# A change to a kernel

A Trainium2 kernel in Tile. Each change is traced through the code before it is run; then its result is given, and at the end why.

## The inputs

From the reference program:

~~~python
D_MODEL = 1024
BATCH = 1
SEQ = 256
DEPTH = 1
HEAD_DIM = 64
SWA_Q_HEADS = 8
SWA_KV_HEADS = 2
SWA_GROUP = SWA_Q_HEADS // SWA_KV_HEADS
WINDOW = 128
FOX_HEADS = 4
MLA_HEADS = 4
MLA_Q_RANK = 256
MLA_KV_RANK = 128
MLA_NOPE_DIM = 64
MLA_ROPE_DIM = 32
MLA_V_DIM = 64
ROPE_THETA = 10000.0
REL_BUCKETS = 32
REL_MAX_DIST = 128
D_FF = 2816
CONV_WIDTH = 3
Q_BLOCK = 128
EPS = 1e-6
NEG_INF = -1e30
SWA_WIDTH = SWA_Q_HEADS * HEAD_DIM
FOX_WIDTH = FOX_HEADS * HEAD_DIM
MLA_WIDTH = MLA_HEADS * MLA_V_DIM
MIX_WIDTH = SWA_WIDTH + FOX_WIDTH + MLA_WIDTH
SWA_COLS = (SWA_Q_HEADS + 2 * SWA_KV_HEADS) * HEAD_DIM
FOX_COLS = 3 * FOX_HEADS * HEAD_DIM + FOX_HEADS
MLA_COLS = MLA_Q_RANK + MLA_KV_RANK + MLA_ROPE_DIM
IN_COLS = SWA_COLS + FOX_COLS + MLA_COLS
MLA_QK_DIM = MLA_NOPE_DIM + MLA_ROPE_DIM
GLA_HEADS = 4
GLA_DK = 64
GLA_DV = 128
GLA_KEY_W = GLA_HEADS * GLA_DK
GLA_VAL_W = GLA_HEADS * GLA_DV
GLA_GATE_RANK = 16
GLA_GATE_NORMALIZER = 16.0
GLA_CHUNK = 64
def setup_inputs(seed=0):
    out = dict(first_inputs(seed))
    for name, value in second_inputs(seed + 1).items():
        if name != "x":
            out[name + "_2"] = value
    return out
def setup_inputs(seed=0):
    import zlib
    import numpy as np
    out = dict(_drawn_inputs(seed))
    spreads = {}
    factors = {'swa_sinks': 3.383,
     'b_alpha_2': 4.084,
     'gla_norm_g_2': 3.243,
     'pool_scale_2': 3.422,
     'b_router_group_2': 17.685,
     'b_router_expert_2': 27.131,
     'norm2_g_2': 2.881}
    for name, (base, spread) in spreads.items():
        noise = np.random.default_rng([zlib.crc32(name.encode()), seed]).standard_normal(out[name].shape)
        drawn = base * np.exp(spread * noise) if base else spread * noise
        out[name] = __import__('jax').numpy.asarray(drawn.astype(out[name].dtype))
    for name, factor in factors.items():
        out[name] = (out[name] * factor).astype(out[name].dtype)
    return out
~~~

## The kernel

This version passes the check below. Parts that the changes do not touch are left out, as marked.

~~~python
from contextlib import ExitStack, nullcontext
import numpy as np
import concourse.bass as bass
import concourse.tile as tile
from concourse import mybir
from concourse._compat import with_exitstack
F32 = mybir.dt.float32
F32R = mybir.dt.float32r
BF16 = mybir.dt.bfloat16
I32 = mybir.dt.int32
ACTF = mybir.ActivationFunctionType
ALU = mybir.AluOpType
# ... lines 13 to 18 left out
def constants():
# ... lines 20 to 34 left out
    oh = np.zeros((32, 384), f)
    ng = np.full((8, 384), NEG, f)
    for col in range(128, 256):
        oh[bucket[255 - col], col] = 1
        ng[:, col] = 0
    c["oh_rel"] = np.ascontiguousarray(np.roll(oh[:, ::-1], -1, 1))
# ... lines 41 to 58 left out
    for g, w in enumerate((2, 4, 8, 16)):
        for tt in range(256):
            lo = max(0, tt - w + 1)
            band[lo:tt + 1, g, tt] = f(1) / f(min(tt + 1, w))
            band[tt, g, tt] -= f(1)
# ... lines 64 to 78 left out
def emit(ctx, tc, I, C, out, dump=None, stop=None):
# ... lines 80 to 101 left out
    def queued():
        return tc.issue_after(line[0].ins) if line[0] else nullcontext()
# ... lines 104 to 119 left out
    def keep_warm(n, first=None):
        if n:
            b = bank()
            if first is not None:
                for _ in range(n):
                    mm(b[:, 0:128], first, first, True, True)
                return
            with tc.issue_after(last_mm[0].ins):
                for _ in range(n):
# ... lines 129 to 131 left out
    def tk(t):
        return slice(t * 128, (t + 1) * 128)
    plan, rings = [], []
    ready = {}
    free = [Slot(ring) for _ in range(NA)]
    def open_ring(st, n, **kw):
        i = len(rings)
        rings.append(i)
        p = st.enter_context(tc.tile_pool(name=f"ring{i}", bufs=n, **kw))
        free.extend(Slot(p) for _ in range(n))
        pump(n)
    def add_load(key, parts, second=(), keep=False):
        plan.append((key, parts, second, keep))
    def pump(n=1):
        rest = []
        for _ in range(n):
# ... lines 148 to 153 left out
            rest.append((key, second))
            while plan and plan[0][0] in ready:
                fill(*plan.pop(0)[:2])
        for r_ in rest:
            fill(*r_)
# ... lines 159 to 165 left out
    def drop(*keys):
        for k in keys:
            free.append(ready.pop(k)[1])
        pump(len(keys))
    turns, own, srcs = [0], [0], [spl, spl, spl, lent]
    def split(views, p=None):
        if p is None:
            p = srcs[turns[0] % len(srcs)]
            turns[0] += 1
        if p is lent:
# ... lines 176 to 179 left out
        else:
            i = own[0] % 3 if p is spl else ""
            own[0] += p is spl
            H, L = [p.tile([128, 1024], F32R, name="w" + q, tag=f"w{q}{i}") for q in "HL"]
        for f_, raw in views:
            hv, lv = f_(H), f_(L)
            act.activation(out=hv, in_=raw, func=ACTF.Copy)
            dve.tensor_tensor(out=lv, in0=raw, in1=hv.bitcast(F32), op=ALU.subtract)
# ... lines 188 to 190 left out
    def split_act(o, src, **kw):
        act.activation(out=o[0], in_=src, func=ACTF.Copy)
        last_low[0] = dve.tensor_tensor(out=o[1], in0=src, in1=o[0].bitcast(F32), op=ALU.subtract)
# ... lines 194 to 203 left out
    def feed(units, side=None, per=1, ahead=3):
        q = []
        n = 0
        for i in range(len(units)):
            while n < len(units) and n <= i + (ahead(i) if callable(ahead) else ahead):
                q.append(units[n][0]())
# ... lines 210 to 212 left out
    def step(side, n=1):
        if side is not None:
            for _ in range(n):
                if next(side, None) is None:
                    return
    def drain(side):
        for _ in side:
            pass
    def rr(*gens):
        gens = list(gens)
        while gens:
            for g_ in list(gens):
                if next(g_, None) is None:
# ... lines 226 to 231 left out
    def then(f):
        return lambda: None, lambda _: f()
# ... lines 234 to 244 left out
    def units_a(key, n, hT, evac, hold=False):
# ... lines 246 to 253 left out
        def mk(i, u):
# ... lines 255 to 259 left out
            def run(HL):
# ... lines 261 to 263 left out
                held.append((i, u, HL))
# ... lines 265 to 270 left out
    def units_rows(keys, aT, ys, tail, spare={}, mid=None, order=()):
        n = 2 * len(keys)
        held = []
        def one(c, t, HL, hfs, last):
            for hf in hfs:
                s_ = slice(hf * 512, (hf + 1) * 512)
                proj_a(ys[t][hf], (HL[0][:, s_], HL[1][:, s_]), aT(c, t), c == 0, last)
        def mk(c):
            def prep():
                HL = split([(lambda t: t[:, :], v3(take(keys[c // 2]), 2, 1024)[:, c % 2, :])],
                           spare.get(c))
# ... lines 282 to 284 left out
            def run(HL):
                one(c, 0, HL, (0, 1), c == n - 1)
                held.append((c, HL))
                if mid and c == n - 1:
                    mid()
                if c < n - tail or c == n - 1:
                    HLs = dict(held)
                    for o_ in c == n - 1 and order or [(c_, (0, 1), c_ == n - 1) for c_, _ in held]:
                        if callable(o_):
                            o_()
                        else:
                            one(o_[0], 1, HLs[o_[0]], o_[1], o_[2])
# ... lines 297 to 299 left out
    last_pow, last_sq, last_v = [None], [None], [None]
# ... lines 301 to 307 left out
    def diag_rows(o, r, n):
        dve.tensor_tensor(out=o, in0=ident[:, None, :].to_broadcast([128, n, 128]),
                          in1=r[:, 0:n, None].to_broadcast([128, n, 128]), op=ALU.mult)
    def rstd_halves(h0, h1, dve_half, by_sqrt=False):
        s = sm.tile([128, 2], F32, name="ssq", tag="ssq")
        j = yp.tile([128, 512], BF16, name="junk", tag="junk")
        act.activation(out=j, in_=h0, func=ACTF.Square, scale=1.0 / 32, accum_out=s[:, 0:1])
# ... lines 315 to 317 left out
        else:
            last_sq[0] = act.activation(out=j, in_=h1, func=ACTF.Square, scale=1.0 / 32, accum_out=s[:, 1:2])
# ... lines 320 to 323 left out
        if by_sqrt:
            act.activation(out=r[:, 1:2], in_=v[:, 0:1], func=ACTF.Sqrt)
            dve.reciprocal(r[:, 2:3], r[:, 1:2])
# ... lines 327 to 347 left out
    def first_norm(t):
        h0, h1 = x[:, t, 0:512], x[:, t, 512:1024]
        r = rstd_halves(h0, h1, t == 0, True)
        for q in range(2):
# ... lines 352 to 356 left out
            for i in range(4):
                k = 4 * q + i
                act.mul(hT[0][:, k, tk(t)], b[:, tk(i)], g_col[:, k:k + 1])
                dve.scalar_tensor_tensor(out=hT[1][:, k, tk(t)], in0=b[:, tk(i)], scalar=g_col[:, k:k + 1],
                                         in1=hT[0][:, k, tk(t)].bitcast(F32), op0=ALU.mult, op1=ALU.subtract)
    def post(y, t, g):
        r = rstd_halves(y[0], y[1], False)
        with tc.issue_after(last_v[0].ins):
# ... lines 365 to 367 left out
        for q in range(2):
            s_ = slice(q * 512, (q + 1) * 512)
            dve.scalar_tensor_tensor(out=x[:, t, s_], in0=y[q], scalar=r[:, 0:1], in1=x[:, t, s_],
# ... lines 371 to 376 left out
    def cload(name, shape, dt=F32, eng=None, p=const):
        t = p.tile(shape, dt, name="c_" + name)
# ... lines 379 to 432 left out
    def branch_loads(j):
        cs = slice(256 * j, 256 * j + 256)
# ... lines 435 to 439 left out
        branch_loads(j)
    wo2 = I["w_out_2"][0].rearrange("(k p) n -> p k n", p=128)
    for i in range(4):
        add_load(("wo2", i), [(lambda t: v3(t, 2, 1024), wo2[:, 2 * i:2 * i + 2, :])])
    pieces = [(slice(512 * h + a, 512 * h + b), h, slice(a, b))
              for h, a, b in ((0, 0, 512), (1, 0, 256), (1, 256, 512))]
    def gate_up_loads(b):
        whole = b != 2
        for nm in ("w_exp_gate_2", "w_exp_up_2"):
            for e in range(4 * b, 4 * b + 4):
                src = I[nm][0, e].rearrange("(p k) f -> p k f", k=8)
                halves = [[(lambda t, k=k: v3(t, 8, 256)[:, k, :], src[:, k, :])]
                          for k in (slice(0, 4), slice(4, 8))]
                if whole:
                    add_load((nm, e), [(lambda t: v3(t, 8, 256), src)], keep=True)
# ... lines 455 to 461 stand in the diff
                add_load(("ed", e), *[[(lambda t, c=c, s_=s_: v3(t, 2, 1024)[:, c, s_], src[:, c, s_])] for c in rows],
                         keep=True)
    def expert_loads():
        for b in range(8):
            gate_up_loads(b)
            if b:
                down_loads(b - 1)
        down_loads(7)
    expert_loads()
    pump(NA)
    hT = new_hT(hp)
    keep_warm(0, ones)
    for t in range(2):
        first_norm(t)
        keep_warm(0 if t else 4)
# ... lines 477 to 482 left out
    sx = ap_ctx.enter_context(tc.tile_pool(name="sx", bufs=2))
# ... lines 484 to 497 left out
    def bias_rows():
# ... lines 499 to 503 left out
        for i in range(2):
            d_ = dsc[:]
            dma(br[i], bass.AP(d_.tensor, d_.offset + 1536 * i, [[1, 128], [384, 4], [1, 256]]), pool)
            r_ = br[i][:]
            dve.tensor_copy(out=bias[:, 4 * i:4 * i + 4, :],
                            in_=bass.AP(r_.tensor, r_.offset + 255, [list(r_.ap[0]), [256, 4], [-1, 256]]))
# ... lines 510 to 527 left out
    def vec(name, i):
        c_ = vrow[name] + i
        return vecs[:, c_:c_ + 1]
    qT, kT = at("qT", [128, 4, 256]), at("kT", [128, 2, 256])
    vf, fz = at("vf", [128, 2, 384]), at("fz", [128, 2, 4])
    def k_evac(ps):
        for g in range(2):
            for r in range(2):
                (act.copy if r else dve.tensor_copy)(kT[64 * r:64 * r + 64, g, :], ps[64 * g:64 * g + 64, :])
    def cols_unit(key, i, c, evac):
        return unit_b((key, i), lambda r: v3(r, 8, 256)[:, :, tk(c)], 8, 128, hT, evac, c == 1)
    def vf_evac(t, ps):
        dve.tensor_tensor(out=fz[:, t, :], in0=ps[:, 384:388], in1=fbB, op=ALU.add)
        act.copy(vf[:, t, :], ps[:, 0:384])
    units = (units_a("vf", 388, hT, vf_evac, True)
             + [unit_b(("sk", 0), lambda r: v3(r, 8, 128), 8, 128, hT, k_evac, True)]
             + [cols_unit("sq", c // 2, c % 2, lambda ps, c=c: act.mul(qT[:, c, :], ps, 0.125)) for c in range(4)])
    feed(units[:6] + [then(bias_rows)] + units[6:])
    b = bank()
    pe.transpose(b[:, 0:vr], vt[0:vr, :], ident[0:vr, 0:vr])
    for i in range(2):
        pe.transpose(b[:, 32 + 88 * i:120 + 88 * i], cv[:, i, :], ident[0:88, 0:88])
    dve.tensor_copy(out=vecs[:, 0:vr], in_=b[:, 0:vr])
    dve.tensor_copy(out=convp.rearrange("p c k -> p (c k)"), in_=b[:, 32:32 + 176])
    with tc.issue_after(last_pow[0].ins):
        g_mix = gain_rows(I["group_norm"])
    dump("vf", vf)
# ... lines 555 to 560 stand in the diff
                           bias=nm[:, i:i + 1], accum_out=l[:, i:i + 1])
            if i % 2:
                yield 1
    def transpose_p(P, kt, eng):
        b = bank()
        for i in range(4):
            pe.transpose(b[:, tk(i)], P[:, i, tk(kt)], ident)
        pt = sx.tile([128, 512], F32, name="pt", tag="pt", bufs=5)
        (act.copy if eng else dve.tensor_copy)(pt, b)
        return pt
# ... lines 571 to 577 stand in the diff
        st = sx.tile([128, 1], F32, name="st1", tag="st1", bufs=4)
        j = yp.tile([128, 512], BF16, name="junk", tag="junk")
        act.activation(out=j[:, 0:w], in_=o[:, 0:w], func=ACTF.Square, accum_out=st, scale=float(w ** -0.5))
        yield 1
        rs = rstd(st, 1)
        g_ = g_mix[c0 // 4][:, 128 * (c0 % 4):128 * (c0 % 4) + w]
        dve.scalar_tensor_tensor(out=o[:, 0:w], in0=o[:, 0:w], scalar=rs[:, 0:1], in1=g_, op0=ALU.mult, op1=ALU.mult)
        b = bank()
        for i in range(nh // 2):
            pe.transpose(b[:, tk(i)], o[:, tk(i)], ident)
        split_act([h[:, c0:c0 + nh // 2, tk(n)] for h in mT], v3(b, nh // 2, 128))
        yield 1
    def swa(n):
        nk = 128 * (n + 1)
        per = 512 // nk
        m, l, nm, es = small("m8"), small("l8"), small("nm8"), small("es8")
        Ss = [s_tile(), s_tile()]
        for c0 in range(0, 4, per):
            bv = [v3(b, per, nk) for b in acc2()]
            for i in range(per):
                c = c0 + i
                for par in range(2):
                    r0 = 64 * par
                    mm(bv[par][:, i, :], qT[r0:r0 + 64, c, tk(n)], kT[r0:r0 + 64, c // 2, 0:nk], True, True)
# ... lines 602 to 608 stand in the diff
        dve.scalar_tensor_tensor(out=nm, in0=m, scalar=-1.0, in1=nsink, op0=ALU.mult, op1=ALU.min)
        dve.tensor_tensor(out=es, in0=nm, in1=nsink, op=ALU.subtract)
        act.activation(out=es, in_=es, func=ACTF.Exp)
        for g in range(2):
            yield from exps(Ss[g], nk, nm[:, 4 * g:4 * g + 4], l[:, 4 * g:4 * g + 4])
        dve.tensor_tensor(out=l, in0=l, in1=es, op=ALU.add)
        ob = bank()
        for g in range(2):
            pts = [transpose_p(Ss[g], kt, (g + kt) % 2) for kt in range(n + 1)]
            yield 1
            for i in range(4):
                h = 4 * g + i
                for kt in range(n + 1):
                    mm(ob[:, 64 * h:64 * h + 64], pts[kt][:, tk(i)], vf[:, kt, 64 * g:64 * g + 64], kt == 0, kt == n)
            yield 1
        yield from finish(n, ob, 0, 8, l)
    def causal(n, score, vsl, c0, mask):
        nk = 128 * (n + 1)
        m, l, nm = small("m8"), small("l8"), small("nm8")
        S = s_tile()
        bv = [v3(b, 2, nk) for b in acc2()]
        for i in range(2):
            score([b[:, i, :] for b in bv], i, n, nk)
# ... lines 632 to 638 stand in the diff
        dve.tensor_scalar(out=nm[:, 0:4], in0=m[:, 0:4], scalar1=-1.0, scalar2=None, op0=ALU.mult)
        yield from exps(S, nk, nm, l)
        pts = [transpose_p(S, kt, (n + kt) % 2) for kt in range(n + 1)]
        yield 1
        ob = bank()
        for h in range(4):
            for kt in range(n + 1):
                mm(ob[:, 64 * h:64 * h + 64], pts[kt][:, tk(h)], vsl(kt, h), kt == 0, kt == n)
        yield 1
        yield from finish(n, ob, c0, 4, l)
    cols = cload("cols", [128, 2], p=ab)
    tl = s_tile()
    tri, lf = tl[:, 0:2], tl[:, 2, 0:8].rearrange("p (t h) -> p t h", t=2)
    dma(tri, C["tri"], pool)
    fqT, fkT = at("fqT", [128, 2, 256]), at("fkT", [128, 2, 256])
    lfr, fm = at("lfr", [128, 2, 2, 4], F32R), at("fm", [128, 4, 384])
    def gates():
        az = sx.tile([128, 2, 4], F32, name="az", tag="az", bufs=1)
        act.activation(out=az, in_=fz, func=ACTF.Abs)
        act.activation(out=az, in_=az, func=ACTF.Exp, scale=-1.0)
        act.activation(out=az, in_=az, func=ACTF.Ln, bias=1.0)
        yield 1
        dve.scalar_tensor_tensor(out=lf, in0=fz, scalar=0.0, in1=az, op0=ALU.min, op1=ALU.subtract)
        trr = v3(sx.tile([128, 512], F32R, name="trr", tag="pt", bufs=5), 2, 256)
        act.activation(out=trr, in_=tri, func=ACTF.Copy)
        split_act([lfr[:, i] for i in range(2)], lf)
        for g in range(2):
            b = bank()
            for h in range(2):
                o = 256 * h
                for t in range(2):
                    for i in range(2):
                        mm(b[:, o + 128 * t:o + 256], lfr[:, i, t, 2 * g + h:2 * g + h + 1].to_broadcast([128, 128]),
                           trr[:, t, 128 * t:256], t == 0 and i == 0, t == 1 and i == 1, skip_group_check=True)
            bv, hs = v3(b, 2, 256), slice(2 * g, 2 * g + 2)
            dve.tensor_tensor(out=fm[:, hs, 128:384], in0=cmask[:, None, :].to_broadcast([128, 2, 256]), in1=bv,
                              op=ALU.subtract)
            dve.tensor_tensor(out=fm[:, hs, 0:128], in0=cmask[:, None, 128:256].to_broadcast([128, 2, 128]),
                              in1=bv[:, :, 0:128], op=ALU.subtract)
# ... lines 678 to 707 left out
    def latents(t, c_):
        st = sx.tile([128, 2], F32, name="st", tag="st")
        j = yp.tile([128, 512], BF16, name="junk", tag="junk")
        act.activation(out=j[:, 0:256], in_=c_[:, 0:256], func=ACTF.Square, accum_out=st[:, 0:1], scale=1.0 / 16)
        act.activation(out=j[:, 256:384], in_=c_[:, 256:384], func=ACTF.Square, accum_out=st[:, 1:2],
                       scale=float(128 ** -0.5))
        rs = rstd(st, 2)
        cn = yp.tile([128, 512], F32, name="xs", tag="xs", bufs=2)
        kr = sx.tile([128, 2, 32], F32, name="kr", tag="kr")
        dve.tensor_tensor(out=kr[:, 0, :], in0=c_[:, 384:416], in1=rk[:, t, 0:32], op=ALU.mult)
        dve.tensor_tensor(out=kr[:, 1, 0:16], in0=c_[:, 400:416], in1=rk[:, t, 32:48], op=ALU.mult)
        dve.tensor_tensor(out=kr[:, 1, 16:32], in0=c_[:, 384:400], in1=rk[:, t, 48:64], op=ALU.mult)
        dve.tensor_tensor(out=cn[:, 384:512].rearrange("p (h c) -> p h c", h=4),
                          in0=kr[:, 0, None, :].to_broadcast([128, 4, 32]),
                          in1=kr[:, 1, None, :].to_broadcast([128, 4, 32]), op=ALU.add)
        yield 1
        act.mul(cn[:, 0:256], c_[:, 0:256], rs[:, 0:1])
        dve.tensor_scalar(out=cn[:, 256:384], in0=c_[:, 256:384], scalar1=rs[:, 1:2], scalar2=None, op0=ALU.mult)
# ... lines 726 to 736 left out
    def expand():
# ... lines 738 to 759 left out
        act.copy(vm, v3(b, 2, 256))
# ... lines 761 to 778 left out
    feed([cols_unit("fq", 0, c, lambda ps, c=c: act.mul(fqT[:, c, :], ps, 0.125)) for c in range(2)]
         + [cols_unit("fk", 0, c, lambda ps, c=c: act.copy(fkT[:, c, :], ps)) for c in range(2)], side, 3)
# ... lines 781 to 794 left out
    def first(t):
        with tc.high_priority():
            steps = post(y2[t], t, g_post)
            next(steps)
            if t:
                with tc.issue_after(low[0].ins):
# ... lines 801 to 819 left out
    def later_loads():
        with tc.issue_after(last_pow[0].ins):
# ... lines 822 to 824 left out
    def conv(i, j, ps):
# ... lines 826 to 829 left out
        act.activation(out=u[:, i, :], in_=ps, func=ACTF.Identity,
# ... lines 831 to 835 left out
        if i == 0:
            act.activation(out=u[:, 0, :], in_=u[:, 0, :], func=ACTF.Gelu_apprx_tanh)
# ... lines 838 to 853 left out
    def gv_prep(c):
# ... lines 855 to 857 left out
        gv_hl.append(HL)
# ... lines 859 to 861 left out
    def first_up(jj, i, kh, t, HL):
# ... lines 863 to 868 left out
        if (i, kh) == (1, 1):
            ut = fx.tile([128, 512], F32, name="ut", tag="u", bufs=4)
            (act.copy if jj % 2 else dve.tensor_copy)(ut, first_u[t, jj])
            first_u[t, jj] = ut
    def first_unit(jj, i, kh):
# ... lines 874 to 881 left out
        def run(HL):
            first_up(jj, i, kh, 0, HL)
            pieces1.append((jj, i, kh, HL))
# ... lines 885 to 902 left out
    for j in range(2 * NS, 22):
        units += [up_unit(0, j), up_unit(1, j)]
        if j == 2 * NS:
            units.append(then(lambda: yd.extend([acc2(), acc2()])))
            units += downs[:j - 2]
        elif j > 2:
            units.append(downs[j - 3])
        if j in (14, 15, 18, 19):
            units.append(then(lambda c=(14, 15, 18, 19).index(j): gv_prep(c)))
# ... lines 912 to 916 left out
    free.append(Slot(lent))
# ... lines 918 to 932 left out
    with tc.issue_after(last_low[0].ins):
# ... lines 934 to 936 left out
    v2_ps.append(gv_run(1))
# ... lines 938 to 947 left out
    for t in range(2):
        (act.copy if t else dve.tensor_copy)(v2[:, t, :], v2_ps[t])
    with tc.issue_after(last_pow[0].ins):
# ... lines 951 to 991 left out
    def r_evac(h, ps):
        sg_ = bm1.tile([128, 2, 256], F32, name="mg", tag="mg", bufs=1)[:, 0]
        act.activation(out=sg_, in_=ps, func=ACTF.Sigmoid)
# ... lines 995 to 997 left out
    def gla():
# ... lines 999 to 1004 left out
        act.activation(out=lt, in_=zv, func=ACTF.Abs)
        act.activation(out=lt, in_=lt, func=ACTF.Exp, scale=-1.0)
        act.activation(out=lt, in_=lt, func=ACTF.Ln, bias=1.0)
        yield 1
        dve.scalar_tensor_tensor(out=la, in0=zv, scalar=0.0, in1=lt, op0=ALU.min, op1=ALU.subtract)
# ... lines 1010 to 1017 left out
        ke = bt("ke", [128, 2, 256])
        for c in range(2):
            for n in range(4):
                act.activation(out=ke[:, c, n * 64:(n + 1) * 64], in_=bv[:, c, n * 64:(n + 1) * 64],
                               func=ACTF.Exp, scale=-1.0, bias=bl[:, c, n:n + 1])
        yield 1
        eb = bt("eb", [128, 2, 256])
        act.activation(out=eb, in_=bv, func=ACTF.Exp)
        dve.tensor_tensor(out=ke, in0=ke, in1=kT2, op=ALU.mult)
        enb = bt("enb", [128, 2, 256], tag="t2b")
        act.activation(out=enb, in_=bv, func=ACTF.Exp, scale=-1.0)
        yield 1
        b = bank()
        for t in range(2):
            for c in range(2):
                o = (t * 2 + c) * 128
                pe.transpose(b[:, o:o + 128], ke[:, c, tk(t)], ident)
        kend = bt("kend", [128, 2, 256], tag="t2a")
        act.copy(kend, v3(b, 2, 256))
# ... lines 1037 to 1041 left out
        for n in range(3):
            t, r0 = n // 2, 64 * (n % 2)
            b = bank()
            for h in range(4):
                mm(b[64 * (h % 2):64 * (h % 2) + 64, tk(h // 2)],
                   kend[r0:r0 + 64, t, h * 64:(h + 1) * 64], v2[r0:r0 + 64, t, tk(h)],
                   True, True, skip_group_check=True)
# ... lines 1049 to 1056 left out
            st_.append(S)
# ... lines 1058 to 1060 left out
        for par in range(2):
# ... lines 1062 to 1069 left out
            dve.copy_predicated(out=sc, mask=gmask[:, None, :].to_broadcast([128, 4, 128]), data=v3(b, 4, 128))
            scs.append(sc)
            yield 1
        sq2 = bt("sq2", [128, 2, 2, 256], tag="t4")
        for par in range(2):
# ... lines 1075 to 1086 left out
            act.activation(out=sq2[:, par], in_=v3(ob, 2, 256), func=ACTF.Square)
# ... lines 1088 to 1099 left out
        for c in range(2):
            for h in (2 * c, 2 * c + 1):
                dve.tensor_tensor(out=rT[:, h, :], in0=oT2[:, h % 2, h // 2, :], in1=rT[:, h, :], op=ALU.mult)
            split_act([o_[:, 2 * c:2 * c + 2, :] for o_ in og], rT[:, 2 * c:2 * c + 2, :])
            yield 1
    pm = [bm1.tile([128, 4, 256], F32R, name="pm" + q) for q in "HL"]
    def pooling():
# ... lines 1107 to 1117 left out
        for q in range(2):
# ... lines 1119 to 1122 left out
            for i in range(2):
# ... lines 1124 to 1126 left out
                dve.scalar_tensor_tensor(out=pm[1][:, g, :], in0=ps, scalar=vec("pool_scale_2", g),
                                         in1=pm[0][:, g, :].bitcast(F32), op0=ALU.mult, op1=ALU.subtract)
# ... lines 1129 to 1133 left out
    def gate_unit(i, m):
        def evac(ps):
            act.activation(out=(mix[m] if i else mix_tile(m))[:, i], in_=ps, func=ACTF.Sigmoid)
# ... lines 1137 to 1156 left out
    def router_loads():
# ... lines 1158 to 1176 left out
        T("rk2", [128, 2, 32])
        T("Wt", [128, 2, 32])
        T("cnt_i", [1, 1], I32)
        for n, shape in (("lg", [128, 2, 36]), ("mx", [128, 2, 2]), ("e4", [128, 2, 4]), ("em", [128, 2, 32]),
                         ("ke", [128, 2, 32]), ("m8", [128, 2, 8]), ("k8", [128, 2, 8]), ("ex", [128, 2, 4]),
                         ("sc", [128, 2, 4]), ("cf", [1, 1])):
            G(n, shape)
        mo["A"] = G("A", [128, 32]).bitcast(BF16).rearrange("p (a b) -> p a b", a=2)
# ... lines 1185 to 1200 left out
        pool.tensor_tensor(out=wrt, in0=wrt, in1=gk[:, :, None].to_broadcast([128, 8, 36]), op=ALU.mult)
    work = []
    def steps(n):
        for _ in range(n):
            for g_ in list(work):
                if next(g_, None) is None:
                    work.remove(g_)
    def with_steps(us, n):
        return [(p_, lambda HL, r_=r_: (r_(HL), steps(n))) for p_, r_ in us]
    def finish_gla():
        for _ in rr(*work):
            pass
        b2_ctx.close()
        with tc.issue_after(last_pow[0].ins):
            router_loads()
        open_ring(ctx, 6, side="right", reuse_waits="tile")
        dump("og", og[0].bitcast(F32))
    r_units, p_units = [r_unit(h) for h in range(4)], units_a("pu", 512, hT, lambda t, b: (act.copy if t else dve.tensor_copy)(up[:, t, :], b))
    gates = [gate_unit(i, m) for m in range(8) for i in range(2)]
    units = with_steps([alpha_unit()], 0) + [then(lambda: work.append(gla()))]
    units += with_steps([qk_unit("gk", kT2, 1.0, 0), qk_unit("gk", kT2, 1.0, 1), qk_unit("gq", qT2, 0.125, 0),
                         qk_unit("gq", qT2, 0.125, 1)], 1)
    units += with_steps(r_units, 1) + with_steps(p_units, 1)
    units += [then(lambda: work.append(pooling()))] + with_steps(gates[:8], 1) + [then(finish_gla)] + gates[8:]
    units.append(then(lambda: (free.extend([Slot(hp2), Slot(hp2)]), pump(2))))
    units += [branch_unit(m) for m in range(8)]
    y2 = [acc2(), acc2()]
    xHL = []
    def switch():
# ... lines 1230 to 1249 stand in the diff
        b = bank()
# ... lines 1251 to 1257 stand in the diff
        for i in range(4):
            k = 4 * hf + i
            mm(lgb[t][:, 0:36], xTs[t, hf][:, tk(i)], mo["wrt"][:, k, :], k == 0, k == 7)
    def scale_logits(t):
        r = rstd_halves(x[:, t, 0:512], x[:, t, 512:1024], False)
        stt(R["lg"][:, t], lgb[t][:, 0:36], r[:, 0:1], mo["brt"], ALU.mult, ALU.add)
# ... lines 1264 to 1270 stand in the diff
        gm, gf = R["mx"][:, t, 0:1], R["mx"][:, t, 1:2]
        top(gm, G)
        stt(e4, G, gm, R["rev"][:, 4:8], ALU.is_ge, ALU.mult)
        top(gf, e4)
        dve.tensor_scalar(out=e4, in0=e4, scalar1=gf, scalar2=-3e38, op0=ALU.is_lt, op1=ALU.mult)
        tt(v3(em, 4, 8), e4[:, :, None].to_broadcast(bc), L, ALU.add)
        dve.max(out=m8, in_=em)
# ... lines 1278 to 1284 stand in the diff
                                  yp.tile([128, 1024], F32R, name="wL", tag="yg"))},
                     order=[(4, (0,), False), (4, (1,), False), (6, (0,), False), lambda: (turn(0, 0), turn(0, 1)), (5, (0,), False), (7, (0,), True), (6, (1,), False), lambda: (logits(0, 0), logits(0, 1), scale_logits(0), choose(0)), lambda: turn(1, 0), (5, (1,), False), (7, (1,), True), lambda: logits(1, 0)])
    feed(units + [then(switch)] + wu_)
    rs, rk2, Wt, cnt_i = mo["rs"], mo["rk2"], mo["Wt"], mo["cnt_i"]
    rev, iota, strib, onesb, g2, gf8 = (mo[n] for n in ("rev", "iota", "strib", "onesb", "g2", "gf8"))
    A = mo["A"]
    rb = []
    def rank(t):
        b = bank()
        if t:
            mm(b[:, 0:32], onesb, A[:, 0, :], True, False)
        mm(b[:, 0:32], strib, A[:, t, :], t == 0, True)
        stt(rk2[:, t], A[:, t], -1000.0, b[:, 0:32], ALU.mult, ALU.add)
        if t:
            for t_ in range(2):
                mm(b[0:1, 64:96], onesb[:, 0:1], A[:, t_, :], t_ == 0, t_ == 1)
            rb.append(b)
    def count(b):
        cf = R["cf"]
# ... lines 1304 to 1306 left out
        dve.tensor_copy(out=cnt_i, in_=cf)
    def weights():
        mx, ex, sc = R["mx"], R["ex"], R["sc"]
        tt(ex, R["lg"][:, :, 0:4], mx[:, :, 0:1].to_broadcast([128, 2, 4]), ALU.subtract)
        tt(sc[:, :, 0:1], R["m8"][:, :, 1:2], R["m8"][:, :, 0:1], ALU.subtract)
        act.activation(out=ex, in_=ex, func=ACTF.Exp)
        act.activation(out=sc[:, :, 0:1], in_=sc[:, :, 0:1], func=ACTF.Exp)
        table("silu_and_others")
        dve.tensor_reduce(out=sc[:, :, 1:2], in_=ex, axis=AX.X, op=ALU.add)
        stt(sc[:, :, 2:3], sc[:, :, 0:1], 1.0, sc[:, :, 1:2], ALU.add, ALU.mult)
        dve.reciprocal(sc[:, :, 2:3], sc[:, :, 2:3])
        tt(sc[:, :, 3:4], sc[:, :, 2:3], sc[:, :, 0:1], ALU.mult)
        for t in range(2):
            ke, k8 = R["ke"][:, t], R["k8"][:, t]
            for o, i in ((Wt[:, t], 0), (R["em"][:, t], 1)):
# ... lines 1322 to 1343 stand in the diff
                for i in range(2):
                    act.mul(xg[1][:, 2 * q + i, :], bv[:, i, 1], g2[:, 2 * q + i:2 * q + i + 1])
        if half:
            hots(0)
            for q in range(4):
# ... lines 1349 to 1356 stand in the diff
            for q in range(4):
                part(0, q)
                part(1, q)
        return xg, oh
    def back(et, b_, oh):
        sw = et.tile([128, 2, 4, 32], F32, name="sw", tag="a", bufs=1)
        oh = oh[:, :, 4 * (b_ % 2):4 * (b_ % 2) + 4, :]
        for t in range(2):
            wv = Wt[:, t, 4 * b_:4 * b_ + 4]
            tt(sw[:, t], oh[:, t].bitcast(F32), wv[:, :, None].to_broadcast([128, 4, 32]), ALU.mult)
        b = bank()
        for t in range(2):
            flip(b[:, tk(t)], sw[:, t].rearrange("p e r -> p (e r)"))
        for t in range(2):
            mm(b[:, 256:258], oh[:, t].rearrange("p e r -> p (e r)"), rs[:, t], t == 0, t == 1, skip_group_check=True)
        ohT = et.tile([128, 256], F32R, name="ohT", tag="ohT", bufs=2)
        wsl = et.tile([128, 2], F32, name="wsl", tag="wsl")
# ... lines 1374 to 1377 left out
    def final_start():
        slots = free.pop(0), free.pop(0)
        g, z = (s_.take() for s_ in slots)
        for q in range(2):
            b = bank()
            for k in range(4):
                c_ = 4 * q + k
                mm(b[:, tk(k)], ident[0:8, c_:c_ + 1].to_broadcast([8, 128]), gf8, True, True)
            act.copy(g[:, q * 512:(q + 1) * 512], b)
        return slots, g, v3(z, 2, 1024), sm.tile([128, 2, 4], F32, name="s4", tag="s4")
    def final_piece(st, ys, i):
        _, g, z, s4 = st
        s_, hf, o_ = pieces[i]
        for t in range(2):
            src = ys[t][hf][:, o_]
            if i == 2 and t == 1:
                zp = z[:, t, s_]
                dve.tensor_copy(out=zp, in_=src)
                dve.tensor_tensor_reduce(out=g[:, 1024:1024 + o_.stop - o_.start], in0=zp, in1=zp, op0=ALU.mult,
                                         op1=ALU.add, scale=1.0 / 1024, scalar=0.0, accum_out=s4[:, t, i:i + 1])
            else:
                act.activation(out=g[:, 1536:1536 + o_.stop - o_.start], in_=src,
                               func=ACTF.Square, scale=1.0 / 32, accum_out=s4[:, t, i:i + 1])
            if i < 2:
                tt(z[:, t, s_], src, g[:, s_], ALU.mult)
    def final(st):
        slots, g, z, s4 = st
        s2 = sm.tile([128, 2], F32, name="ssq", tag="ssq")
        dve.tensor_reduce(out=s2, in_=s4[:, :, 0:3], axis=AX.X, op=ALU.add)
        r = rstd(s2, 2)
        s_, hf, o_ = pieces[2]
        with tc.issue_after(last_v[0].ins):
            for t in range(2):
                tt(z[:, t, s_], z[:, t, s_] if t else ys[t][hf][:, o_], g[:, s_], ALU.mult)
        for q, t in ((0, 0), (0, 1), (1, 0), (1, 1)):
            zq = z[:, t, q * 512:(q + 1) * 512]
            if (q, t) == (0, 1):
                act.mul(zq, zq, r[:, t:t + 1])
            else:
# ... lines 1417 to 1424 stand in the diff
            identr = et.tile([128, 128], F32R, name="identr", bufs=1)
            dve.tensor_copy(out=identr, in_=ident)
        def gates(b_):
            xg, oh = nxt[0][b_ % 2], nxt[1]
            gu = bank()
            for i, nm in enumerate(("w_exp_gate_2", "w_exp_up_2")):
                raws = [v3(take((nm, 4 * b_ + c)), 8, 256) for c in range(4)]
                for k in range(8):
                    for c in range(4):
                        mm(gu[32 * c:32 * c + 32, i * 256:(i + 1) * 256], xg[:, k, 32 * c:32 * c + 32],
                           raws[c][:, k, :], k == 0, k == 7, skip_group_check=True)
# ... lines 1436 to 1452 stand in the diff
                flip(b[:, tk(c)], a.rearrange("p (f c) -> p c f", c=2)[:, c, :])
            aT_ = et.tile([128, 2, 128], F32, name="aT_", tag="aT_", bufs=1)
            dve.tensor_copy(out=aT_, in_=v3(b, 2, 128))
            return aT_
        def down(b_, aT_, ohT, wsl):
            raws = [v3(take(("ed", 4 * b_ + c)), 2, 1024) for c in range(4)]
            yp_ = []
            def sums(i):
                s_, hf, o_ = pieces[i]
# ... lines 1462 to 1485 stand in the diff
        line[0] = last_mm[0]
        for b_ in range(8):
# ... lines 1488 to 1506 stand in the diff
    def second_half():
# ... lines 1508 to 1513 stand in the diff
            count(rb[0])
    last = [ctx.enter_context(tc.tile_pool(name=f"last{i}", bufs=1, reuse_waits="tile")) for i in range(5)]
    free.extend(Slot(p_) for p_ in last)
    free.append(Slot(xp))
# ... lines 1518 to 1524 stand in the diff
    with tc.For_i(1, nwin, 1):
        dve.tensor_scalar(out=rk2, in0=rk2, scalar1=-32.0, scalar2=None, op0=ALU.add)
        expert_loads()
        slot = free.pop(0)
        prev = v3(slot.take(), 4, 512)
        for i in range(4):
            dve.tensor_copy(out=prev[:, i], in_=ys[i // 2][i % 2])
        pump(len(free))
        st = experts(et, ys, prev=prev)
        final(st)
_INS = [
    "x", "attn_pre_norm", "w_in", "forget_bias", "swa_sinks", "rel_bias", "q_latent_norm", "w_uq",
    "kv_latent_norm", "w_ukv", "group_norm", "w_out", "attn_post_norm", "ffn_pre_norm", "w_up",
    "conv_w", "conv_b", "w_down", "ffn_post_norm", "norm1_g_2", "w_in_2", "w_alpha_up_2",
    "b_alpha_2", "gla_norm_g_2", "w_gla_branch_2", "pool_w_2", "pool_scale_2", "w_pool_branch_2",
# ... lines 1540 to 1542 left out
def kernel(**inputs):
# ... lines 1544 to 1551 left out
    ins = {n: dram(n, inputs[n]) for n in _INS}
    cst = {n: dram("const_" + n, a) for n, a in constants().items()}
    out = nc.dram_tensor("out_0_dram", (1, 256, 1024), F32, kind="ExternalOutput").ap()
    with tile.TileContext(nc) as tc:
        emit(tc, ins, cst, out)
    r = _run(nc, [arrays], core_ids=[0])
    return r.results[0]["out_0_dram"]
~~~

## The check

Each version is built for the chip and then run in the instruction-level simulator with its race detector on. The run must end, and the outputs must be finite and agree with the reference within bounds. A version can fail by a data race, a semaphore race, a deadlock, NaN or inf, wrong values, a read of memory that it has not written, or a refusal by the build. The simulator fills memory that was never written with NaN and refuses most reads of bytes that still belong to an earlier tile. Tile gives a tile its slot at its first write; tiles of one tag take their slots in the order in which the code first writes them, while other ready work may be reordered; a deadlock over slots is found when the kernel is built. The race detector takes semaphore waits and drains, with what follows from them, as order. Queue order serves between TensorE's matmuls and transposes, except in the row-tile case below; on another engine it does not order a compute instruction's write after an earlier compute instruction's read, whatever the distance. It also counts as data races, when nothing orders them, two engines on one PSUM bank and 32-partition quadrant, reads included; two matmuls from different row tiles of one tiling mode into one bank and quadrant; and two Pool instructions in which different Q7 cores both read or both write the same 16 partitions, the cores being counted from each operand's start partition. A wait on an engine's compute instruction covers its earlier compute instructions. Most reads of SBUF or PSUM bytes last written under another tensor's name are refused, padding included.

## Change 1, to the kernel above

~~~diff
--- before.py
+++ after.py
@@ -455,7 +455,7 @@
                 else:
                     add_load((nm, e), *halves, keep=True)
     def down_loads(b):
-        for s_ in [p_[0] for p_ in pieces] if b == 7 else [slice(0, 1024)]:
+        for s_ in {6: [slice(0, 512), slice(512, 1024)], 7: [p_[0] for p_ in pieces]}.get(b, [slice(0, 1024)]):
             for e in range(4 * b, 4 * b + 4):
                 src = I["w_exp_down_2"][0, e].rearrange("(p c) n -> p c n", c=2)
                 rows = [slice(0, 1), slice(1, 2)] if b == 1 else [slice(0, 2)]
@@ -555,6 +555,7 @@
     cmask = cload("cmask", [128, 256], p=ab)
     def small(name):
         return sx.tile([128, 8], F32, name=name, tag=name, bufs=6)
+    last_red = [None]
     def exps(S, nk, nm, l):
         for i in range(4):
             act.activation(out=S[:, i, :nk], in_=S[:, i, :nk], func=ACTF.Exp,
@@ -571,7 +572,8 @@
     def finish(n, ob, c0, nh, l):
         w = 64 * nh
         r_ = small("r8")
-        dve.reciprocal(r_[:, 0:nh], l[:, 0:nh])
+        with tc.issue_after(last_red[0].ins):
+            dve.reciprocal(r_[:, 0:nh], l[:, 0:nh])
         o = sx.tile([128, 512], F32, name="o", tag="o")
         dve.tensor_tensor(out=v3(o, nh, 64), in0=v3(ob, nh, 64),
                           in1=r_[:, 0:nh, None].to_broadcast([128, nh, 64]), op=ALU.mult)
@@ -602,7 +604,7 @@
             for par in range(2):
                 for i in range(per):
                     h = 2 * (c0 + i) + par
-                    dve.tensor_tensor_reduce(
+                    last_red[0] = dve.tensor_tensor_reduce(
                         out=Ss[h // 4][:, h % 4, 0:nk], in0=bv[par][:, i, :], in1=bias[:, h, 256 - nk:256],
                         op0=ALU.add, op1=ALU.max, scale=1.0, scalar=-3e38, accum_out=m[:, h:h + 1])
                 yield 1
@@ -632,7 +634,7 @@
         for par in range(2):
             for i in range(2):
                 h = 2 * i + par
-                dve.tensor_tensor_reduce(
+                last_red[0] = dve.tensor_tensor_reduce(
                     out=S[:, h, 0:nk], in0=bv[par][:, i, :], in1=mask(h, n),
                     op0=ALU.add, op1=ALU.max, scale=1.0, scalar=-3e38, accum_out=m[:, h:h + 1])
             yield 1
@@ -1230,20 +1232,24 @@
         h_ctx.close()
         xh = ctx.enter_context(tc.tile_pool(name="xh", bufs=1, side="right", reuse_waits="tile"))
         xHL.extend(xh.tile([128, 2, 8, 128], F32R, name="x" + q) for q in "HL")
-    def split_x(t):
-        xH, xL = xHL
-        xv = x[:, t].rearrange("p (d k) -> p k d", k=8)
-        act.activation(out=xH[:, t], in_=xv, func=ACTF.Copy)
-        tt(xL[:, t], xv, xH[:, t].bitcast(F32), ALU.subtract)
+    def x_halves(t, hf):
+        ds = slice(64 * hf, 64 * hf + 64)
+        return [x[:, t, 512 * hf:512 * hf + 512].rearrange("p (d k) -> p k d", k=8)] + [x_[:, t, :, ds] for x_ in xHL]
+    def split_high(t, hf):
+        xv, xH, _ = x_halves(t, hf)
+        act.activation(out=xH, in_=xv, func=ACTF.Copy)
+    def split_low(t, hf):
+        xv, xH, xL = x_halves(t, hf)
+        tt(xL, xv, xH.bitcast(F32), ALU.subtract)
     R = mo
     def tt(o, a, c_, op):
-        dve.tensor_tensor(out=o, in0=a, in1=c_, op=op)
+        return dve.tensor_tensor(out=o, in0=a, in1=c_, op=op)
     def stt(o, a, sc, b, op0, op1):
         return dve.scalar_tensor_tensor(out=o, in0=a, scalar=sc, in1=b, op0=op0, op1=op1)
     def top(o, n):
         dve.tensor_reduce(out=o, in_=n, axis=AX.X, op=ALU.max)
     bc = [128, 4, 8]
-    lgb, xTs = {}, {}
+    lgb, xTs, last_xs = {}, {}, {}
     def turn(t, hf):
         s_ = slice(hf * 512, (hf + 1) * 512)
         tt(x[:, t, s_], x[:, t, s_], y2[t][hf], ALU.add)
@@ -1251,7 +1257,7 @@
         for i in range(4):
             last_mm[0] = pe.transpose(b[:, tk(i)], x[:, t, 512 * hf + 128 * i:512 * hf + 128 * i + 128], ident)
         xTs[t, hf] = yp.tile([128, 512], F32, name="xs", tag="xs", bufs=2)
-        (act.copy if hf else dve.tensor_copy)(xTs[t, hf], b)
+        last_xs[hf] = (act.copy if hf else dve.tensor_copy)(xTs[t, hf], b)
     def logits(t, hf):
         if hf == 0:
             lgb[t] = bank()
@@ -1264,7 +1270,14 @@
         rs_ = R["rs"][:, t]
         act.activation(out=rs_[:, 0:1], in_=r[:, 0:1], func=ACTF.Copy)
         tt(rs_[:, 1:2], r[:, 0:1], rs_[:, 0:1].bitcast(F32), ALU.subtract)
-        split_x(t)
+        if t == 0:
+            with tc.issue_after(last_xs[1].ins):
+                for hf in range(2):
+                    split_high(0, hf)
+            with tc.issue_after(last_xs[0].ins):
+                for hf in range(2):
+                    split_low(0, hf)
+    last_pick = [None]
     def choose(t):
         G, L = R["lg"][:, t, 0:4], R["lg"][:, t, 4:36].rearrange("p (g e) -> p g e", g=4)
         e4, em, ke, m8, k8 = (R[n][:, t] for n in ("e4", "em", "ke", "m8", "k8"))
@@ -1278,7 +1291,7 @@
         stt(v3(ke, 4, 8), v3(em, 4, 8), m8[:, 1:2], R["rev"][:, None, :].to_broadcast(bc), ALU.is_ge, ALU.mult)
         stt(ke, em, m8[:, 1:2], ke, ALU.is_gt, ALU.add)
         dve.max(out=k8, in_=ke)
-        dve.tensor_scalar(out=R["A"][:, t], in0=ke, scalar1=k8[:, 1:2], scalar2=None, op0=ALU.is_ge)
+        last_pick[0] = dve.tensor_scalar(out=R["A"][:, t], in0=ke, scalar1=k8[:, 1:2], scalar2=None, op0=ALU.is_ge)
     wu_ = units_rows([("wo2", i) for i in range(4)],
                      lambda c, t: (mix[c][:, 0, tk(t)], mix[c][:, 1, tk(t)]), y2, 4,
                      {5: lambda: (gb.tile([128, 1024], F32R, name="wH", tag="gain"),
@@ -1322,22 +1335,22 @@
                 dve.tensor_scalar(out=o, in0=ke, scalar1=k8[:, i:i + 1], scalar2=sc[:, t, 2 + i:3 + i],
                                   op0=ALU.is_equal, op1=ALU.mult)
             tt(Wt[:, t], Wt[:, t], R["em"][:, t], ALU.add)
-    def gather(et, p_, half=None):
+    def gather(et, p_, half=None, late=None):
         oh = et.tile([128, 2, 8, 32], F32R, name="oh", tag="oh", bufs=1)
         xg = [gb.tile([128, 8, 128], F32, name="xg", tag="gain") for _ in range(2)]
         bq = {}
         def hots(t):
-            tt(oh[:, t], rk2[:, t, 8 * p_:8 * p_ + 8, None].to_broadcast([128, 8, 32]),
+            last_pick[0] = tt(oh[:, t], rk2[:, t, 8 * p_:8 * p_ + 8, None].to_broadcast([128, 8, 32]),
                iota[:, None, :].to_broadcast([128, 8, 32]), ALU.is_equal)
-        def part(t, q):
+        def part(t, q, js=(0, 1)):
             if t == 0:
                 bq[q] = bank()
             for i in range(2):
-                for j in range(2):
+                for j in js:
                     mm(bq[q][:, i * 256:(i + 1) * 256], xHL[j][:, t, 2 * q + i, :],
                        oh[:, t].rearrange("p e r -> p (e r)"),
                        t == 0 and i == 0 and j == 0, t == 1 and j == 1, skip_group_check=True)
-            if t:
+            if t and 1 in js:
                 bv = bq[q].rearrange("p (k b s) -> p k b s", k=2, b=2)
                 ks = slice(2 * q, 2 * q + 2)
                 tt(xg[0][:, ks, :], bv[:, :, 0], g2[:, ks, None].to_broadcast([128, 2, 128]), ALU.mult)
@@ -1349,8 +1362,10 @@
                 part(0, q)
             half()
             hots(1)
-            for q in range(4):
-                part(1, q)
+            late()
+            for js in ((0,), (1,)):
+                for q in range(4):
+                    part(1, q, js)
         else:
             hots(0)
             hots(1)
@@ -1417,8 +1432,8 @@
                 dve.tensor_scalar(out=zq, in0=zq, scalar1=r[:, t:t + 1], scalar2=None, op0=ALU.mult)
             dma(out[0, tk(t), q * 512:(q + 1) * 512], zq, act if (q, t) == (0, 1) else sp)
         free.extend(slots)
-    def experts(et, ys, hook=None, prev=None, half=None):
-        nxt = gather(et, 0, half)
+    def experts(et, ys, hook=None, prev=None, half=None, late=None):
+        nxt = gather(et, 0, half, late)
         if hook:
             hook()
         if prev is None:
@@ -1436,17 +1451,20 @@
                 drop(*[(nm, 4 * b_ + c) for c in range(4)])
                 if i == 0:
                     ohT, wsl, rsl = back(et, b_, oh)
+                    if b_ == 7:
+                        st.append(final_start())
             a = et.tile([128, 256], F32, name="a", tag="a", bufs=1)
             act.activation(out=a, in_=gu[:, 0:256], func=ACTF.Silu, scale=rsl)
             stt(a, gu[:, 256:512], rsl, a, ALU.mult, ALU.mult)
-            if b_ == 0 and prev is None:
+            if b_ == 4 and prev is None:
                 for t in range(2):
                     for hf in range(2):
                         for xp_ in xHL:
                             mm(ys[t][hf].rearrange("p (d k) -> p d k", k=8), identr,
                                xp_[:, t].rearrange("p k d -> p d k")[:, 64 * hf:64 * hf + 64, :],
-                               xp_ is xHL[0], False, skip_group_check=True)
+                               False, False, skip_group_check=True)
             return a, ohT, wsl
+        st = []
         def turned(a):
             b = bank()
             for c in range(2):
@@ -1462,24 +1480,25 @@
                 for t in range(2):
                     for j in range(2):
                         mm(ys[t][hf][:, o_], ohT[:, tk(t)], yp_[i][:, j, 0:o_.stop - o_.start],
-                           b_ == 0 and o_.start == 0 and prev is not None and j == 0, b_ == 7 and j == 1, skip_group_check=True)
+                           b_ == 0 and o_.start == 0 and j == 0, b_ == 7 and j == 1, skip_group_check=True)
                     if b_ == 7 and prev is not None:
                         tt(ys[t][hf][:, o_], ys[t][hf][:, o_], prev[:, 2 * t + hf, o_], ALU.add)
                 if b_ == 7:
-                    final_piece(st, ys, i)
+                    final_piece(st[0], ys, i)
             for i, (s_, hf, o_) in enumerate(pieces):
                 db = bank()[:, o_]
                 for cc in range(2):
                     for c in range(4):
                         mm(db[32 * c:32 * c + 32, :], aT_[:, cc, 32 * c:32 * c + 32], raws[c][:, cc, s_],
                            cc == 0, cc == 1, skip_group_check=True)
-                if i:
-                    sums(i - 1)
+                if i == 2:
+                    sums(0)
                 n = o_.stop - o_.start
                 y = et.tile([128, 2, 256 if i == 1 else 512], F32R, name="y", tag=f"y{i % 2}", bufs=1)
                 yp_.append(y)
                 act.mul(y[:, 0, 0:n], db, wsl)
                 stt(y[:, 1, 0:n], db, wsl, y[:, 0, 0:n].bitcast(F32), ALU.mult, ALU.subtract)
+            sums(1)
             sums(2)
             drop(*[("ed", 4 * b_ + c) for c in range(4)])
         held = None
@@ -1488,19 +1507,22 @@
             a, ohT, wsl = gates(b_)
             if b_ % 2 and b_ < 7:
                 nxt = gather(et, b_ // 2 + 1)
-            if b_ == 7:
-                st = final_start()
             if held:
                 down(b_ - 1, *held)
             held = turned(a), ohT, wsl
         down(7, *held)
         line[0] = None
-        return st
+        return st[0]
+    split_high(1, 0)
+    with tc.issue_after(last_pick[0].ins):
+        split_low(1, 0)
     turn(1, 1)
     keep_warm(3)
     logits(1, 1)
     keep_warm(0)
     scale_logits(1)
+    with tc.issue_after(last_sq[0].ins):
+        split_high(1, 1)
     rank(0)
     dense.close()
     dump("x3", x)
@@ -1508,6 +1530,9 @@
         choose(1)
         rank(1)
         keep_warm(0)
+    def late():
+        with tc.issue_after(last_pick[0].ins):
+            split_low(1, 1)
     def after_gather():
         with tc.issue_after(last_v[0].ins):
             weights()
@@ -1518,7 +1543,7 @@
     pump(len(last) + 1)
     et = ctx.enter_context(tc.tile_pool(name="et", bufs=2, reuse_waits="tile"))
     ys = [acc2(), acc2()]
-    st = experts(et, ys, after_gather, half=second_half)
+    st = experts(et, ys, after_gather, half=second_half, late=late)
     dump("Wt", Wt)
     nwin = nc.values_load(cnt_i[0:1, 0:1], min_val=1, max_val=8)
     final(st)
~~~

### Trace

1. The hunks in order.
 - `down_loads`: b=6 is now loaded in two column halves.
 - `last_red`: records the last `tensor_tensor_reduce` on DVE; `finish` queues its reciprocal behind it.
 - `split_x` becomes `x_halves`, `split_high` (ACT) and `split_low` (DVE); `tt` now returns.
 - `turn` records `last_xs[hf]`; `scale_logits` splits only t=0; `choose` and `hots` record `last_pick`.
 - `gather` gains `late`, and `part` gains `js`.
 - `final_start` moves into `gates(7)`, at i=0.
 - The residual matmuls into `ys` move from b_=0 to b_=4 with start False; `sums` now starts at b_=0.
 - `down` calls sums(0) at i=2, then sums(1) and sums(2) after the loop.
 - New calls split t=1 around `turn(1,1)` and inside `late`.

2. Halved loads at b=6. The plan becomes ed24..27 columns 0:512, then ed24..27 columns 512:1024, then b=7. Could the second half lack a tile, or take a second slot? `while plan and plan[0][0] in ready: fill(*plan.pop(0)[:2])` fills an already-ready key without a slot. After e27's first half, four entries match and are filled, and e28 stops the loop. The two halves cover 0:1024 for both c rows, so `raws[c][:, cc, s_]` finds all its bytes written, provided e27 was pumped before down(6). The slot count in step 6 covers that.

3. Reciprocal behind `last_red`. Is it None at the first `finish`? Both `swa` and `causal` trace their reduces before `finish`, so it is not. Can the edge close a cycle? The recorded reduce is always traced earlier than the reciprocal. It needs score matmuls into `acc2()` tiles, an S tile and an m8 tile. The S tiles of `swa` and `causal` are released by `transpose_p` and m8 by the `nm` operation; neither needs a reciprocal. The one resource held until after the reciprocal is `ob`. Another generator's `bv` could wait for that slot only if the banks ran out between the first `ob` matmul and the reciprocal. `bank` and `acc2` are defined in left-out lines. The gather gives a bound: four `bq` tiles are live while `rank(1)` takes another, so at least five banks serve `bank()`. This bound does not show whether one `ob` per generator fits beside the `bv` tiles. No printed line yields a cycle; a small risk stays.

4. Coverage of the split. For hf=1, x columns 512:1024 as `(d k)` with k=8 give d of 0..63, put at `ds`=64:128. The old view put column 8d+k at [k,d], and column 512 is d=64, which agrees. Shapes are [128,8,64] on both sides. Writers: (0,0) and (0,1), high and low, in `scale_logits(0)`; (1,0) high and low after `feed`; (1,1) high after `scale_logits(1)`; (1,1) low in `late`. All eight parts are written. Is x final each time? `turn(1,0)` sits in the order list before the feed ends, and `turn(1,1)` precedes split_high(1,1). Both are final.

5. Order anchors and gather readers. `last_xs[1]` is an ACT copy guarding ACT work, and `last_xs[0]` a DVE copy guarding DVE work. `last_pick[0]` is set by `choose(0)` before split_low(1,0), and by `hots(1)` before `late()`; the latter relies on `tt` returning, which it now does. `last_sq` is set by the ACT branch with `dve_half` False. In the gather, `part(1, q, (0,))` reads xH of t=1, complete by then; `late()` writes the last quarter of xL before the js=(1,) passes read it. Flags: the start fires only at t=0, i=0, j=0, and the stop at t=1, j=1. `if t and 1 in js` evacuates after j=1 only. Do the other calls break with late=None? They have `half` None and take the else branch, where `js` defaults to both.

6. `final_start` inside gates(7). The plan takes 96 slots (8 gate/up plus 4 down per b; duplicate keys take none). At i=0 of b=7, seven full gate pairs (56), downs 0..5 (24) and four gates have been dropped: 84. With N slots, the free count is N-12, and two are popped, so N≥14. In the loop `prev` holds one, so N≥15. Printed slots: ring 6, hp2 2, lent 1, last 5, xp 1, making 15 before NA. That suffices for both. The plan is then empty, so ed24..27 and ed28..31 are fully loaded, and z's late first write has no later load of its ring traced ahead of it. `st=[]` is bound before `gates` is called; down(7) and the return use `st[0]`, still a 4-tuple.
 Bank demand: gu stays live while `back` takes one and `final_start` two that ACT empties. Those copies do not depend on the up matmuls.

7. `ys` accumulation. Does something add onto stale bits, or lose a partial sum? At b_=0, sums(0) issues a start for ys[t][0], j=0. sums(1) issues a start on ys[t][1][:,0:256], clearing the whole bank's bits. sums(2), `o_.start`=256, has no start, finds clear bits and overwrites; j=1 adds. The Trainium skill's PSUM page states this: `first_mm` clears the bank's bits, and a later matmul without it overwrites where the bit is clear. The order sums(1) then sums(2) is kept. Could the start at 0:256 be scheduled after 256:512? sums(2) needs the third y, produced after the second y on the same ACT and DVE queues, and both matmuls touch one `ys` bank in PE order.
 Residual: gates(4) is traced after down(2), so every column's bit is set and start False adds x. No later start exists, since starts need b_==0. The middle trip (b_=4) and the last (j=1 stops at b_=7) leave downs 3..7 adding. The sum is the same terms in another order. In the loop (`prev` not None) the residual is skipped and the flags are as before. `identr` is written before b_=4.

8. The y tags. y0 serves i=0 and i=2 with bufs=1, y1 serves i=1. With i=2, sums(0) is traced before the second y0 tile, so its reader comes first and the slot frees. y1 is read by sums(1) before the next down writes it. Did the old order give i=1 something it needs? db(1) is a separate bank emptied by its own `act.mul` and `stt`, so no.

9. First write of `ys` moves from gates(0) to down(0). `y2` is read by `turn(1,1)`, traced earlier, so its banks are released. Holding four banks later only lowers the pressure in gather(1). Operands stay legal: ACT and DVE on SBUF fp32, and no Pool access is added.

10. Weighing. The riskiest new access is the start-less residual into `ys` at b_=4; `b_ == 0 and o_.start == 0 and j == 0`, run in down(0), closes it. Next is the read of ed24..27's second halves, closed by the fill loop. What remains is the hidden bank allocator together with the reciprocal edge, where no printed cycle exists. The forecast is a pass.

Verdict before the run: it passes the check (chance of passing: 85 in 100).

### Result

The version passed the check. It also gave the right result on a Trainium2 chip.

## Why change 1 passed

A near version read memory that it had not written, or went out of bounds:

~~~text
RuntimeError: Attempt to read data for sbuf tensor xH_5073 (id: 688) accessed memory that's potentially conflicting with
  - ogL_3674 (line 999, id: 524)
~~~

From that version to this one:

~~~diff
--- before.py
+++ after.py
@@ -456,5 +456,5 @@
                     add_load((nm, e), *halves, keep=True)
     def down_loads(b):
-        for s_ in [p_[0] for p_ in pieces] if b == 7 else [slice(0, 1024)]:
+        for s_ in {6: [slice(0, 512), slice(512, 1024)], 7: [p_[0] for p_ in pieces]}.get(b, [slice(0, 1024)]):
             for e in range(4 * b, 4 * b + 4):
                 src = I["w_exp_down_2"][0, e].rearrange("(p c) n -> p c n", c=2)
@@ -1452,4 +1452,6 @@
                 if i == 0:
                     ohT, wsl, rsl = back(et, b_, oh)
+                    if b_ == 7:
+                        st.append(final_start())
             a = et.tile([128, 256], F32, name="a", tag="a", bufs=1)
             act.activation(out=a, in_=gu[:, 0:256], func=ACTF.Silu, scale=rsl)
@@ -1463,4 +1465,5 @@
                                False, False, skip_group_check=True)
             return a, ohT, wsl
+        st = []
         def turned(a):
             b = bank()
@@ -1482,5 +1485,5 @@
                         tt(ys[t][hf][:, o_], ys[t][hf][:, o_], prev[:, 2 * t + hf, o_], ALU.add)
                 if b_ == 7:
-                    final_piece(st, ys, i)
+                    final_piece(st[0], ys, i)
             for i, (s_, hf, o_) in enumerate(pieces):
                 db = bank()[:, o_]
@@ -1489,6 +1492,6 @@
                         mm(db[32 * c:32 * c + 32, :], aT_[:, cc, 32 * c:32 * c + 32], raws[c][:, cc, s_],
                            cc == 0, cc == 1, skip_group_check=True)
-                if i:
-                    sums(i - 1)
+                if i == 2:
+                    sums(0)
                 n = o_.stop - o_.start
                 y = et.tile([128, 2, 256 if i == 1 else 512], F32R, name="y", tag=f"y{i % 2}", bufs=1)
@@ -1496,4 +1499,5 @@
                 act.mul(y[:, 0, 0:n], db, wsl)
                 stt(y[:, 1, 0:n], db, wsl, y[:, 0, 0:n].bitcast(F32), ALU.mult, ALU.subtract)
+            sums(1)
             sums(2)
             drop(*[("ed", 4 * b_ + c) for c in range(4)])
@@ -1504,6 +1508,4 @@
             if b_ % 2 and b_ < 7:
                 nxt = gather(et, b_ // 2 + 1)
-            if b_ == 7:
-                st = final_start()
             if held:
                 down(b_ - 1, *held)
@@ -1511,5 +1513,8 @@
         down(7, *held)
         line[0] = None
-        return st
+        return st[0]
+    split_high(1, 0)
+    with tc.issue_after(last_pick[0].ins):
+        split_low(1, 0)
     turn(1, 1)
     keep_warm(3)
~~~

The place most easily broken is the cut of `split_x` into quarters. The gather reads all of `xHL[j][:, t, 2 * q + i, :]`, which is 128 columns of d for both values of t. `x_halves` gives each call only the 64 columns in `ds`. The lines `split_high(1, 0)` and `split_low(1, 0)` write the first 64 columns for t=1. With (0,0) and (0,1) in `scale_logits(0)`, `split_high(1, 1)`, and `split_low(1, 1)` in `late`, all four high and four low quarters are written before the `part` calls that read them.

The near version has no call for (1,0) in either matrix. Nothing wrote `xH[:, 1, :, 0:64]` there. Some of those bytes still belonged to `ogL`, and the message names exactly an `xH` read against `ogL`. The reader is likely the j=0 matmul of `part(1, q, (0,))`, the first in the code's order to touch that quarter; the message gives no reading line. The deciding rule comes from the check and the message: most reads of SBUF or PSUM bytes last written under another tensor's name are refused.

The moved residual also holds. `b_ == 0 and o_.start == 0 and j == 0` fires only in `down(0)`, so the start-less matmuls at `b_ == 4` add to set bits, as the Trainium skill's PSUM page describes. A later residual with a start flag was not run.

The trace in hindsight. The forecast was right. Step 4 decided it: it lists the writers of each part and names "(1,0) high and low after `feed`", the very calls the near version lacks. Recounted, the eight parts are two t by two hf by high and low. Step 6's 84 drops, N-12 free slots and 15 printed slots also recount correctly. One sentence of step 3 is false: `ob` is not the one resource held until after the reciprocal, because `dve.reciprocal(r_[:, 0:nh], l[:, 0:nh])` also reads `l`, so its `l8` slot is held until then, and a later `exps` writes such a slot through `accum_out`. The build found no cycle there either. Step 10 ranked the `ys` residual first and passed over this split. Step 3 leaned on left-out `bank` and `acc2`, and step 5's `last_sq` on a partly left-out branch. The pass settles both doubts for this build: no slot cycle was found and the anchor existed.

To carry over. When one call that fills a whole tile is cut into calls per half and per token block, list every (t, half, high/low) part against a call that is traced before the first read of that part.
